# A change to a kernel

A Trainium2 kernel in raw Bass for eight cores. Each change is traced through the code before it is run; then its result is given, and at the end why.

## The inputs

From the reference program:

~~~python
D_MODEL = 2048
BATCH = 2
SEQ = 4096
DEPTH = 1
CHUNK = 64
D_LRU = 1024
LRU_HEADS = 16
LRU_HEAD_DIM = D_LRU // LRU_HEADS
LRU_CONV = 4
LRU_C = 8.0
D_SC = 1024
SC_CONV = 3
D_FF = 5632
FFN_CONV = 3
N_BRANCH = 2
EPS = 1e-6
IN_COLS = 2 * D_LRU + 3 * D_SC + N_BRANCH * D_MODEL
kernel_name = "hybrid_rglru_shortconv_convffn_block"
def setup_inputs(seed: int = 0) -> dict:
    key = jax.random.key(seed)
    ks = jax.random.split(key, 20)
    f32 = jnp.float32
    nrm = lambda k, shp, fan: jax.random.normal(k, shp, f32) * (fan ** -0.5)
    a0 = jax.random.uniform(ks[9], (D_LRU,), f32, 0.9, 0.999)
    return {
        "x": jax.random.normal(ks[0], (BATCH, SEQ, D_MODEL), f32),
        "g_mix": 1.0 + 0.02 * jax.random.normal(ks[1], (D_MODEL,), f32),
        "w_in": nrm(ks[2], (D_MODEL, IN_COLS), D_MODEL),
        "lru_conv_w": nrm(ks[3], (LRU_CONV, D_LRU), LRU_CONV),
        "lru_conv_b": 0.01 * jax.random.normal(ks[4], (D_LRU,), f32),
        "lru_wa": nrm(ks[5], (LRU_HEADS, LRU_HEAD_DIM, LRU_HEAD_DIM), LRU_HEAD_DIM),
        "lru_ba": 0.01 * jax.random.normal(ks[6], (D_LRU,), f32),
        "lru_wx": nrm(ks[7], (LRU_HEADS, LRU_HEAD_DIM, LRU_HEAD_DIM), LRU_HEAD_DIM),
        "lru_bx": 0.01 * jax.random.normal(ks[8], (D_LRU,), f32),
        "lru_lambda": jnp.log(a0) - jnp.log1p(-a0),
        "lru_w_out": nrm(ks[10], (D_LRU, D_MODEL), D_LRU),
        "sc_conv_w": nrm(ks[11], (SC_CONV, D_SC), SC_CONV),
        "sc_w_out": nrm(ks[12], (D_SC, D_MODEL), D_SC),
        "w_o": nrm(ks[13], (D_MODEL, D_MODEL), D_MODEL),
        "g_ffn": 1.0 + 0.02 * jax.random.normal(ks[14], (D_MODEL,), f32),
        "ffn_w_up": nrm(ks[15], (D_MODEL, 2 * D_FF), D_MODEL),
        "ffn_conv_w": nrm(ks[16], (FFN_CONV, 2 * D_FF), FFN_CONV),
        "ffn_w_down": nrm(ks[17], (D_FF, D_MODEL), D_FF),
        "g_final": 1.0 + 0.02 * jax.random.normal(ks[18], (D_MODEL,), f32),
    }
~~~

## The kernel

This version passes the check below. Parts that the changes do not touch are left out, as marked.

~~~python
import numpy as np
from contextlib import ExitStack
import concourse.bass as bass
import concourse.mybir as mybir
from concourse.bass_utils import run_bass_kernel_spmd
F32 = mybir.dt.float32
BF16 = mybir.dt.bfloat16
U8 = mybir.dt.uint8
AF = mybir.ActivationFunctionType
ALU = mybir.AluOpType
D = 2048
KC = 16
NWIN = 3
WM = 1028
W = 1026
HALO = 2
NG = 3
GW = 342
# ... lines 19 to 25 left out
SLAB = 8192
# ... lines 27 to 34 left out
NPAR = P_G1 + 16
NU = 32
NPRE = 24
SC = [("sc", c, p, t) for c in range(8) for p in "cvb" for t in range(3)]
NSTART = 5
# ... lines 40 to 46 stand in the diff
        plan[i][1].append(rest.pop(0))
        if i in (2, 4, 8, 10, 12, 13, 16, 18, 20, 21):
            plan[i][1].append(rest.pop(0))
    assert not rest
    for w in (1, 2):
        plan[8 * w - 2][1].append(("rs", w, 0))
        plan[8 * w - 2][2].append(("rs", w, 1))
    for c in range(8):
        plan[NPRE - 1 + c][2].append(("lg", c, 0))
        plan[NPRE + c][0].append(("lg", c, 1))
# ... lines 57 to 63 stand in the diff
        for p in PLAN[i][s]:
            if p[0] == "sc" and p[2:] == ("b", 0):
                if place == (s if s == 0 or ("sc", p[1], "v", 2) not in PLAN[i][1] else 2):
                    return p[1]
    return None
def piece_bank(p):
    return 6 + PIECE_NO[p] % 2
def evac_count(p):
    if p[0] == "sc":
        return p[2], 3 * p[1] + p[3] + 1
    return p[0], (2 if p[0] == "rs" else 3) * p[1] + p[2] + 1
# ... lines 75 to 88 left out
def result_order():
    order = [(("st0",), ()), (("bc0",), ())]
    def piece(p):
        last = ()
        if p[0] == "sc" and p[3] == 2 and sc_slab(p)[1] == 128:
            last = (sc_slab(p)[0],)
        if p[0] == "lg" and p[2] == 2:
            last = (("in", p[1]),)
        return (p, last)
# ... lines 98 to 105 stand in the diff
        order.append((("gx", i), ()))
        order += [piece(p) for p in PLAN[i][1]]
        if i + 2 < NU:
            order.append((("lx", i + 2), ()))
        order += [piece(p) for p in PLAN[i][2]]
    for j in range(16):
        for br in range(2):
            order.append((("ig", j, br), (("in", 20 + j),) if br == 1 else ()))
            order.append((("op", j, br), (("oc", j // 2),) if j % 2 == 1 and br == 1 else ()))
# ... lines 115 to 138 left out
RESULTS = result_order()
RESULT_NO = {key: n + 1 for n, (key, _) in enumerate(RESULTS)}
# ... lines 141 to 149 left out
def build_program():
    nc = bass.Bass("TRN2", target_bir_lowering=False)
    xw = nc.dram_tensor("xw", [NWIN * 1024, D], F32, kind="ExternalInput").ap()
    xpT_d = nc.dram_tensor("xpT", [NWIN, 128, KC, 1024], F32, kind="ExternalInput").ap()
# ... lines 154 to 160 left out
    gwa_d = nc.dram_tensor("gwa", [128, 8 * 128], F32, kind="ExternalInput").ap()
    gwx_d = nc.dram_tensor("gwx", [128, 8 * 128], F32, kind="ExternalInput").ap()
# ... lines 163 to 165 left out
    with ExitStack() as es:
# ... lines 167 to 169 left out
        def at(name, shape, dt, off):
            return nc.alloc_sbuf_tensor_at(name, shape, dt, offset=off)
        R_A = base0
        R_Z = R_A + 32896
        R_Y = R_Z + 16416
        R_C = R_Y + 16416
        R_D = R_C + 32832
        O_XT, O_RS, O_DG, O_SC = 34880, 43072, 47168, 49216
        D_SIZE = 57472
        R_E = R_D + D_SIZE
# ... lines 180 to 183 left out
        xT = at("xT", [128, 24, 1024], BF16, R_Y)
# ... lines 185 to 189 left out
        xcb = at("xcb", [128, 1024], BF16, R_D + 32832)
        xt = at("xt", [128, D], F32, R_D + O_XT)
        gg = [at("gg%d" % i, [128, W], F32, R_D + O_XT + 4128 * i) for i in range(2)]
        RS = at("RS", [128, 1024], F32, R_D + O_RS)
        wdg = at("wdg", [128, 4, 128], F32, R_D + O_DG)
        sb_c = at("sb_c", [128, WM], F32, R_D + O_SC)
        sb_cv = at("sb_cv", [128, WM], F32, R_D + O_SC + 4128)
        hs = [at("hs%d" % i, [128, W], F32, R_D + O_SC + 4128 * i) for i in range(2)]
        xm_off = [R_D + 4128 * k for k in range(8)] + [R_D + O_SC + 4128 * k for k in range(2)]
        xm_off += [R_Z + 4128 * k for k in range(3)] + [R_E + 3 * SLAB + 8256 + 4128 * k for k in range(3)]
        xm = [at("xm%d" % k, [128, WM], F32, xm_off[k]) for k in range(KC)]
# ... lines 201 to 207 stand in the diff
        h2T = at("h2T", [128, NG, KC, GW], BF16, R_C)
        o = R_D
        sgl = at("sgl", [128, W], F32, o + 16512)
        tm1 = at("tm1", [128, W], F32, o + 20640)
        xs = [at("xs%d" % i, [128, GW], F32, o + i * 1376) for i in range(8)]
        sq = [at("sq%d" % i, [128, GW], F32, o + (8 + i) * 1376) for i in range(2)]
        sacc = [at("sacc%d" % i, [128, 384], F32, o + O_RS + i * 1536) for i in range(2)]
        dg = at("dg", [128, 3, 128], F32, o + O_DG)
        wox = [at("wox%d" % i, [128, SLAB // 2], BF16, o + 24800 + i * SLAB) for i in range(2)]
# ... lines 217 to 225 left out
        gwa = at("gwa_s", [128, 8, 128], BF16, o); o += 2048
        gwx = at("gwx_s", [128, 8, 128], BF16, o); o += 2048
        sm = at("small", [128, 128], F32, o); o += 512
# ... lines 229 to 232 left out
        ps = nc.alloc_psum_tensor("ps", [128, 8, 512], F32)
        def sem(name):
            return es.enter_context(nc.semaphore(name))
        par_in, gw_in, identf_in = sem("par_in"), sem("gw_in"), sem("identf_in")
        slab_in = [sem("slab_in%d" % i) for i in range(NSLOT)]
# ... lines 238 to 244 stand in the diff
        stored = [sem("stored%d" % i) for i in range(TB)]
        result, xT_free = sem("result"), sem("xT_free")
# ... lines 247 to 252 stand in the diff
        gg_out = sem("gg_out")
        scc_out, sca_init = sem("scc_out"), sem("sca_init")
        sig_done = sem("sig_done")
        sq_done, rms_done = sem("sq_done"), sem("rms_done")
# ... lines 257 to 262 stand in the diff
        tap_done, xcb_done, ix_done, u_done, scan_done = sem("tap_done"), sem("xcb_done"), sem("ix_done"), sem("u_done"), sem("scan_done")
        hh_done, state_done, halo_done = sem("hh_done"), sem("state_done"), sem("halo_done")
        ylg_done = sem("ylg_done")
        cv_done, sct_done, z_done = sem("cv_done"), sem("sct_done"), sem("z_done")
        tm_done, pm_done, merged_done = sem("tm_done"), sem("pm_done"), sem("merged_done")
        wo_added, sacc_done, rs2_done, dg_done, h2_done = sem("wo_added"), sem("sacc_done"), sem("rs2_done"), sem("dg_done"), sem("h2_done")
        utap_done, gated_done, dn_added = sem("utap_done"), sem("gated_done"), sem("dn_added")
        fin_added, frs_done, fdg_done, fin_done = sem("fin_added"), sem("frs_done"), sem("fdg_done"), sem("fin_done")
        facc_done = sem("facc_done")
        evac = {"c": scc_out, "v": cv_done, "b": z_done, "rs": rs_out, "lg": gg_out}
        def colp(c0):
            return par[:, c0:c0 + 1]
        def ps3(b0):
            return ps[:, b0:b0 + 3, 0:GW]
        def v3(t_ap):
            return t_ap.rearrange("p (g n) -> p g n", g=NG)
        def v2(t_ap):
# ... lines 280 to 285 stand in the diff
            s = m // 2
            t = slab[SLOT[SLAB_NO[("wo", s)]]] if s < NSLOT else wox[s - NSLOT]
            return t[:, :].rearrange("p (k n) -> p k n", k=16), (m % 2) * 128
        def dn_pair(n):
            return 2 * ((3 + n) % 4)
        def tensor_program(pe):
# ... lines 292 to 301 left out
            def stats(a, b0, nb):
                for b in range(nb):
                    last = pe.matmul(ps[:, b0, b:b + 1], lhsT=a[:, b * 128:(b + 1) * 128], rhs=onesf[:, 0:1], start=True, stop=True)
                last.then_inc(result, 1)
            def spread(b0, nb):
                pe.matmul(ps[:, b0, 0:nb * 128], lhsT=onesf[:, :], rhs=dg[:, 0:nb, :], start=True, stop=True).then_inc(result, 1)
# ... lines 308 to 311 left out
            def piece(p):
                n, bk = PIECE_NO[p], piece_bank(p)
                if n >= 2:
                    name, cnt = evac_count(PIECES[n - 2])
                    pe.wait_ge(evac[name], cnt)
                if p[0] == "rs":
                    pe.wait_ge(wdg_done, 8 * p[1] + 4 * p[2] + 4)
                    pe.matmul(ps[:, bk, :], lhsT=onesf[:, :], rhs=wdg[:, :, :], start=True, stop=True).then_inc(result, 1)
                    return
                if p[0] == "sc":
                    key, w0 = sc_slab(p)
                    c0, c1 = sc_cols(p)
                else:
                    key, w0 = ("in", p[1]), 128
                    c0, c1 = 2 + GW * p[2], 2 + GW * (p[2] + 1)
                wait_slab(key)
                wv = slab_view(key, 16)
                for k in range(KC):
                    last = pe.matmul(ps[:, bk, 0:c1 - c0], lhsT=wv[:, k, w0:w0 + 128], rhs=hT[:, k, c0:c1],
                                     start=(k == 0), stop=(k == KC - 1))
                last.then_inc(result, 1)
            def lx_project(i):
                w, c = i // 8, i % 8
                b0 = lx_bank(i)
                if i == 0:
                    pe.wait_ge(scc_out, 2)
                elif i == 1:
                    pe.wait_ge(scc_out, 3)
                    pe.wait_ge(cv_done, 1)
                elif i < NPRE + 2:
                    pe.wait_ge(lx_scaled, i - 1)
                else:
                    pe.wait_ge(lx_copied, i - 1 - NPRE)
                if w == 0:
                    pe.wait_ge(w_scaled, 16 * (c // 2 + 1))
# ... lines 347 to 355 stand in the diff
                            r_ = xT[:, (16 * w + k) % 24, 512 * h:512 * (h + 1)]
                        else:
                            l_ = slab_view(("in", c), 16)[:, k, 0:128]
                            r_ = hT[:, k, 4 + 512 * h:4 + 512 * (h + 1)]
                        last = pe.matmul(ps[:, b0 + h, :], lhsT=l_, rhs=r_, start=(k == 0), stop=(k == KC - 1))
                    if w < NWIN and c == 7 and k in (3, 7, 11):
                        last.then_inc(xT_free, 1)
                last.then_inc(result, 1)
            def gate_matmul(i, which):
                for g in range(2):
                    last = pe.matmul(ps[:, 4 + g, :], lhsT=(gwa, gwx)[which][:, i % 8, :],
# ... lines 367 to 374 left out
            pe.matmul(ps[:, 6, :], lhsT=onesf[:, :], rhs=dg0[:, 4:8, :], start=True, stop=True)
            pe.wait_ge(mdg_done, 9)
            pe.matmul(ps[:, 7, 0:4], lhsT=onesf[:, :], rhs=dg0[:, 8, 0:4], start=True, stop=True).then_inc(result, 1)
            wait_slab(("in", 8))
            wv0 = slab_view(("in", 8), 16)
            for k in range(KC):
                pe.wait_ge(h_done, k + 1)
                for n in range(NSTART):
                    c0, c1 = sc_cols(SC[n])
                    w0 = sc_slab(SC[n])[1]
                    last = pe.matmul(ps[:, n, 0:c1 - c0], lhsT=wv0[:, k, w0:w0 + 128], rhs=hT[:, k, c0:c1],
# ... lines 386 to 396 stand in the diff
                if i >= 1:
                    pe.wait_ge(tanh_done, 2 * i)
                else:
                    pe.wait_ge(cv_done, 2)
                gate_matmul(i, 0)
                for p in PLAN[i][0]:
                    piece(p)
                pe.wait_ge(tanh_done, 2 * i + 1)
                gate_matmul(i, 1)
                for p in PLAN[i][1]:
                    piece(p)
# ... lines 408 to 539 left out
            for tb in range(TB):
                for m in range(KC):
# ... lines 542 to 544 left out
                    for cl in range(2 * FG):
                        gsrc = gated[(NGRP - 2 + cl // FG) % 2]
                        last = pe.matmul(ps[:, n % 6, 0:TBW], lhsT=wd[cl // 2][:, cl % 2, m * 128:(m + 1) * 128],
# ... lines 548 to 550 left out
                    if tb >= 1 and m == FSTAT_AT:
                        fin_stats(tb - 1)
                    if tb >= 1 and m == FCAST_AT:
                        fin_spread(tb - 1)
            fin_stats(TB - 1)
# ... lines 556 to 581 stand in the diff
                                   scale=colp(P_G1 + kk)).then_inc(w_scaled, 1)
            def sc_acc(c):
                act.wait_ge(cv_done, 3 * c + 3)
                act.activation(out=sb_c[:, 0:W], in_=sb_cv[:, 2:WM], func=AF.Copy,
                               scale=colp(P_SCW + c * 3 + 2)).then_inc(sca_init, 1)
            def read_piece(p, bk=None):
                bk = piece_bank(p) if bk is None else bk
                if p[0] == "sc" and p[2] == "c":
                    act.wait_ge(result, RESULT_NO[p])
                    if p[1] >= 1:
                        act.wait_ge(z_done, 3 * p[1])
                    c0, c1 = T3[p[3]], T3[p[3] + 1]
                    act.activation(out=sb_c[:, c0:c1], in_=ps[:, bk, 0:c1 - c0], func=AF.Copy).then_inc(scc_out, 1)
                elif p[0] == "lg":
                    act.wait_ge(result, RESULT_NO[p])
                    if p[1] >= 2:
                        act.wait_ge(ylg_done, p[1] - 1)
                    act.activation(out=gg[p[1] % 2][:, GW * p[2]:GW * (p[2] + 1)], in_=ps[:, bk, 0:GW],
                                   func=AF.Gelu_apprx_tanh).then_inc(gg_out, 1)
            def lx_copy(i):
                act.wait_ge(result, RESULT_NO[("lx", i)])
                act.wait_ge(scan_done, i - 1)
                act.activation(out=v2(ab[i % 2][:, 3:1027]), in_=ps[:, lx_bank(i):lx_bank(i) + 2, :], func=AF.Copy).then_inc(lx_copied, 1)
            def xc_start(i):
# ... lines 606 to 614 left out
                act.activation(out=xc[i % 2][:, :], in_=ab[i % 2][:, 3:1027], func=AF.Identity,
                               scale=colp(P_CW4 + c * 4 + 3), bias=colp(P_CB + c)).then_inc(xc_init, 1)
            def gate_tanh(i, which):
                act.wait_ge(result, RESULT_NO[(("ga", "gx")[which], i)])
# ... lines 619 to 623 left out
                dst = (rr, ii)[which][i % 2]
                pcol = (56, 64)[which] + i % 8
                act.activation(out=v2(dst[:, :]), in_=ps[:, 4:6, :], func=AF.Tanh,
                               bias=sm[:, pcol:pcol + 1], scale=0.5).then_inc(tanh_done, 1)
            act.wait_ge(par_in, 16)
            act.activation(out=sm[:, 48:56], in_=par[:, P_LAM:P_LAM + 8], func=AF.Exp, scale=-1.0).then_inc(lam_act, 1)
            act.wait_ge(lam_act, 1)
            act.activation(out=sm[:, 48:56], in_=sm[:, 48:56], func=AF.Ln, bias=1.0, scale=1.0).then_inc(lam_act, 1)
            for k in range(KC):
                act.wait_ge(xm_in[k], 16)
                if k >= 3:
                    act.wait_ge(macc_done, k - 2)
                dst = sacc0[:, 0:WM] if k == 0 else sq0[k % 2][:, :]
                act.activation(out=dst, in_=xm[k][:, :], func=AF.Square).then_inc(msq_done, 1)
            act.wait_ge(const_done, 9)
            act.activation(out=sm[:, 122:123], in_=sm[:, 72:73], func=AF.Sqrt)
# ... lines 640 to 661 stand in the diff
                q, c = i % 2, i % 8
                gate_tanh(i, 0)
                if i >= 1:
                    for p in PLAN[i - 1][2]:
                        read_piece(p)
# ... lines 667 to 671 left out
                for p in PLAN[i][0]:
# ... lines 673 to 679 left out
                act.activation(out=ab[q][:, 0:1024], in_=rr[q][:, :], func=AF.Exp, scale=sm[:, 8 + c:9 + c],
                               bias=sm[:, 8 + c:9 + c]).then_inc(a_done, 1)
                act.activation(out=rr[q][:, :], in_=rr[q][:, :], func=AF.Exp, scale=sm[:, c:c + 1],
                               bias=sm[:, c:c + 1]).then_inc(a2_done, 1)
                act.wait_ge(a2_done, i + 1)
                act.activation(out=rr[q][:, :], in_=rr[q][:, :], func=AF.Sqrt, scale=-1.0,
                               bias=1.0).then_inc(root_done, 1)
                if acc_place(i, 2) is not None:
                    sc_acc(acc_place(i, 2))
                for p in PLAN[i][1]:
                    read_piece(p)
                if i + 1 < NPRE:
                    act.activation(out=sm[:, 121:122], in_=sm[:, 72:73], func=AF.Tanh)
                if i < 14:
# ... lines 694 to 704 stand in the diff
                act.wait_ge(result, RESULT_NO[("ig", j, br)])
                if br == 1:
                    act.wait_ge(tm_done, j + 1)
                elif j >= 1:
                    act.wait_ge(merged_done, j)
                act.activation(out=v3(sgl[:, :]), in_=ps3(0), func=AF.Sigmoid).then_inc(sig_done, 1)
            def wo_rms(g):
                act.wait_ge(result, RESULT_NO[("st", g)])
                if g >= 1:
                    act.wait_ge(rs2_done, g)
                act.activation(out=sm[:, 80:83], in_=ps[:, 6, 0:3], func=AF.Sqrt, scale=1.0 / D,
                               bias=sm[:, 72:73]).then_inc(rms_done, 1)
            for g in range(NG):
                for m in range(KC):
                    n = KC * g + m
                    act.wait_ge(wo_added, n + 1)
                    if m == 0:
                        if g >= 2:
                            act.wait_ge(result, RESULT_NO[("st", g - 2)])
                        dst = sacc[g % 2][:, 0:GW]
                    else:
                        if n >= 3:
                            act.wait_ge(sacc_done, (KC - 1) * g + max(m - 2, 0))
                        dst = sq[n % 2][:, :]
                    act.activation(out=dst, in_=xr[:, m, g * GW:(g + 1) * GW], func=AF.Square).then_inc(sq_done, 1)
# ... lines 730 to 732 left out
            for G in range(NGRP):
                for cl in range(FG):
                    u = G * FG + cl
                    for wi in range(2):
                        act.wait_ge(result, RESULT_NO[("up", G, cl, wi)])
# ... lines 738 to 744 left out
                        act.activation(out=v3(upr[wi][:, :]), in_=ps3(3 * wi), func=AF.Copy).then_inc(raw_out, 1)
# ... lines 746 to 748 left out
                        act.activation(out=v3(acc[wi][:, :]), in_=ps3(3 * wi), func=AF.Copy,
                                       scale=colp(pc + 2)).then_inc(acc_out, 1)
# ... lines 751 to 754 left out
            def fin_rms(tb):
                act.wait_ge(result, RESULT_NO[("fst", tb)])
                if tb >= 1:
                    act.wait_ge(frs_done, tb)
                act.activation(out=sm[:, 80:82], in_=ps[:, 6, 0:2], func=AF.Sqrt, scale=1.0 / D,
                               bias=sm[:, 72:73]).then_inc(frms_done, 1)
            for tb in range(TB):
                for m in range(KC):
# ... lines 763 to 766 left out
                    if m == 0:
                        if tb >= 2:
                            act.wait_ge(result, RESULT_NO[("fst", tb - 2)])
                        dst = facc[tb % 2][:, :]
                    else:
                        if n >= 4:
                            act.wait_ge(facc_done, (KC - 1) * tb + max(m - 4, 0))
                        dst = fsq[n % 4][:, :]
                    act.activation(out=dst, in_=xr[:, m, HALO + tb * TBW:HALO + (tb + 1) * TBW],
                                   func=AF.Square).then_inc(fsq_done, 1)
# ... lines 777 to 779 left out
        def vector_program(dve):
            def window_diag(w, h):
                if h == 0:
                    dve.wait_ge(wrms_done, w + 1)
# ... lines 784 to 795 left out
            def sc_taps(c):
                dve.wait_ge(sca_init, c + 1)
                for s, tap in enumerate((1, 0)):
                    if s:
                        dve.wait_ge(sct_done, 2 * c + s)
                    dve.scalar_tensor_tensor(out=sb_c[:, 0:W], in0=sb_cv[:, tap:tap + W],
                                             scalar=colp(P_SCW + c * 3 + tap), in1=sb_c[:, 0:W], op0=ALU.mult,
                                             op1=ALU.add).then_inc(sct_done, 1)
                dve.wait_ge(sct_done, 2 * c + 2)
            def read_piece(p, bk=None):
                bk = piece_bank(p) if bk is None else bk
                if p[0] == "sc" and p[2] == "v":
                    c0, c1 = T3[p[3]], T3[p[3] + 1]
                    dve.wait_ge(result, RESULT_NO[p])
                    dve.wait_ge(scc_out, 3 * p[1] + p[3] + 1)
                    if p[1] >= 1:
                        dve.wait_ge(sca_init, p[1])
                    dve.tensor_tensor(out=sb_cv[:, c0:c1], in0=ps[:, bk, 0:c1 - c0], in1=sb_c[:, c0:c1],
                                      op=ALU.mult).then_inc(cv_done, 1)
                elif p[0] == "sc" and p[2] == "b":
                    if p[3] == 0:
                        sc_taps(p[1])
                    dve.wait_ge(result, RESULT_NO[p])
                    c0, c1 = GW * p[3], GW * (p[3] + 1)
                    dve.tensor_tensor(out=zT[:, p[1], c0:c1], in0=ps[:, bk, 0:GW], in1=sb_c[:, c0:c1],
                                      op=ALU.mult).then_inc(z_done, 1)
                elif p[0] == "rs":
                    dve.wait_ge(result, RESULT_NO[p])
                    dve.tensor_copy(out=RS[:, 512 * p[2]:512 * (p[2] + 1)], in_=ps[:, bk, :]).then_inc(rs_out, 1)
                    if p[2] == 0:
                        window_diag(p[1], 1)
            def lx_scale(i):
                w, c, q = i // 8, i % 8, i % 2
                dve.wait_ge(result, RESULT_NO[("lx", i)])
# ... lines 830 to 838 left out
            def conv(i):
# ... lines 840 to 846 left out
                for s, tap in enumerate((2, 1, 0)):
                    if s:
                        dve.wait_ge(tap_done, 3 * i + s)
                    dve.scalar_tensor_tensor(out=xc[q][:, :], in0=ab[q][:, tap:tap + 1024], scalar=colp(P_CW4 + c * 4 + tap),
                                             in1=xc[q][:, :], op0=ALU.mult, op1=ALU.add).then_inc(tap_done, 1)
                dve.wait_ge(tap_done, 3 * i + 3)
                if i >= 1:
                    dve.wait_ge(result, RESULT_NO[("gx", i - 1)])
                dve.tensor_copy(out=xcb[:, :], in_=xc[q][:, :]).then_inc(xcb_done, 1)
            dve.memset(sm[:, 72:73], EPS).then_inc(const_done, 1)
# ... lines 857 to 859 left out
            dve.memset(sm[:, 16:40], 0.0).then_inc(const_done, 1)
            dve.wait_ge(lam_act, 2)
            dve.tensor_scalar(out=sm[:, 0:8], in0=sm[:, 48:56], scalar1=-8.0, scalar2=None, op0=ALU.mult).then_inc(const_done, 1)
            dve.tensor_scalar(out=sm[:, 8:16], in0=sm[:, 48:56], scalar1=-4.0, scalar2=None, op0=ALU.mult).then_inc(const_done, 1)
            dve.wait_ge(par_in, 16)
            dve.tensor_scalar(out=sm[:, 56:64], in0=par[:, P_BA:P_BA + 8], scalar1=0.5, scalar2=None, op0=ALU.mult).then_inc(const_done, 1)
            dve.tensor_scalar(out=sm[:, 64:72], in0=par[:, P_BX:P_BX + 8], scalar1=0.5, scalar2=None, op0=ALU.mult).then_inc(const_done, 1)
            dve.wait_ge(const_done, 9)
            dve.wait_ge(msq_done, 1)
            for k in range(1, KC):
# ... lines 870 to 872 left out
                dve.tensor_tensor(out=sacc0[:, 0:WM], in0=sacc0[:, 0:WM], in1=sq0[k % 2][:, :], op=ALU.add).then_inc(macc_done, 1)
            dve.wait_ge(identf_in, 16)
            dve.wait_ge(mrms_done, 1)
            dve.reciprocal(out=sm[:, 112:121], in_=sm[:, 96:105]).then_inc(mrs_done, 1)
            dve.wait_ge(mrs_done, 1)
            for b in range(9):
                dve.tensor_scalar(out=dg0[:, b, :], in0=identf[:, :], scalar1=sm[:, 112 + b:113 + b], scalar2=None,
                                  op0=ALU.mult).then_inc(mdg_done, 1)
            dve.wait_ge(result, RESULT_NO[("bc0",)])
            for k in range(KC):
# ... lines 883 to 894 stand in the diff
            for p in PRE[2]:
                read_piece(p)
            for i in range(NU):
                q, k, c = i % 2, i // 8, i % 8
                if i >= 1:
                    for p in PLAN[i - 1][2]:
                        read_piece(p)
# ... lines 902 to 912 left out
                dve.scalar_tensor_tensor(out=ii[q][:, :], in0=ii[q][:, :], scalar=1.0, in1=xc[q][:, :],
                                         op0=ALU.add, op1=ALU.mult).then_inc(ix_done, 1)
# ... lines 915 to 922 left out
                dst = rr[q][:, :] if k < NWIN else hs[q][:, 2:W]
                dve.tensor_tensor_scan(out=dst, data0=ab[q][:, 0:1024], data1=ii[q][:, :],
                                       initial=sm[:, 16 + c:17 + c], op0=ALU.mult, op1=ALU.add).then_inc(scan_done, 1)
# ... lines 926 to 932 left out
                else:
                    dve.wait_ge(hh_done, c + 1)
                    dve.tensor_copy(out=hs[q][:, 0:2], in_=sm[:, 24 + 2 * c:26 + 2 * c]).then_inc(halo_done, 1)
# ... lines 936 to 941 left out
            for j in range(16):
                for br in range(2):
                    dve.wait_ge(result, RESULT_NO[("op", j, br)])
# ... lines 945 to 947 left out
                    else:
# ... lines 949 to 951 left out
                        dve.tensor_tensor(out=merged[:, :, j, :], in0=v3(sgl[:, :]), in1=v3(tm1[:, :]),
                                          op=ALU.add).then_inc(merged_done, 1)
            def wo_sum(g, m):
# ... lines 955 to 959 left out
                dve.tensor_tensor(out=a, in0=a, in1=sq[n % 2][:, :], op=ALU.add).then_inc(sacc_done, 1)
            def wo_diag(g):
                dve.wait_ge(rms_done, g + 1)
                if g >= 1:
                    dve.wait_ge(dg_done, 3 * g)
                    dve.wait_ge(result, RESULT_NO[("bc", g - 1)])
                dve.reciprocal(out=sm[:, 84:87], in_=sm[:, 80:83]).then_inc(rs2_done, 1)
# ... lines 967 to 970 left out
            def wo_norm(g, k):
                if k == 0:
                    dve.wait_ge(result, RESULT_NO[("bc", g)])
                dve.scalar_tensor_tensor(out=h2T[:, g, k, :], in0=xr[:, k, g * GW:(g + 1) * GW], scalar=colp(P_G2 + k),
                                         in1=ps[:, 7, 0:GW], op0=ALU.mult, op1=ALU.mult).then_inc(h2_done, 1)
# ... lines 976 to 993 left out
            def up_tap(u, s, wi):
# ... lines 995 to 1000 left out
                dve.scalar_tensor_tensor(out=acc[wi][:, HALO:W], in0=upr[wi][:, HALO - sh:W - sh],
                                         scalar=colp(pc + tap), in1=acc[wi][:, HALO:W], op0=ALU.mult,
                                         op1=ALU.add).then_inc(utap_done, 1)
            def up_gate(u):
# ... lines 1005 to 1007 left out
                if G >= 2 and cl == 0:
                    dve.wait_ge(result, RESULT_NO[("dn", G - 2, KC - 1)])
                if u == 0:
                    dve.wait_ge(result, RESULT_NO[("wo", NG - 1, KC - 1)])
                dve.tensor_tensor(out=gated[G % 2][:, cl, :], in0=sgf[:, HALO:W], in1=acc[1][:, HALO:W],
                                  op=ALU.mult).then_inc(gated_done, 1)
            for G in range(NGRP):
# ... lines 1015 to 1021 left out
                if down:
                    H, u = G - 1, G * FG + FG - 1
                    for m in range(KC):
                        d0 = dn_pair(m)
                        dve.wait_ge(result, RESULT_NO[("dn", H, m)])
                        if H >= 1:
                            dve.wait_ge(dn_added, 16 * (H - 1) + m + 1)
                        dst = xr[:, m, HALO:W].rearrange("p (b n) -> p b n", b=2)
                        dve.tensor_tensor(out=dst, in0=ps[:, d0:d0 + 2, :], in1=dst, op=ALU.add).then_inc(dn_added, 1)
# ... lines 1031 to 1036 left out
            def fin_diag(tb):
                dve.wait_ge(frms_done, tb + 1)
                if tb >= 1:
                    dve.wait_ge(fdg_done, 2 * tb)
                    dve.wait_ge(result, RESULT_NO[("fbc", tb - 1)])
                dve.reciprocal(out=sm[:, 84:86], in_=sm[:, 80:82]).then_inc(frs_done, 1)
# ... lines 1043 to 1046 left out
            def fin_norm(tb, k):
                if k == 0:
                    dve.wait_ge(result, RESULT_NO[("fbc", tb)])
# ... lines 1050 to 1054 left out
            for tb in range(TB):
                for m in range(KC):
                    n = KC * tb + m
                    dve.wait_ge(result, RESULT_NO[("fn", tb, m)])
                    x3 = xr[:, m, HALO + tb * TBW:HALO + (tb + 1) * TBW]
                    dve.tensor_tensor(out=x3, in0=ps[:, n % 6, 0:TBW], in1=x3, op=ALU.add).then_inc(fin_added, 1)
# ... lines 1061 to 1071 left out
        def gpsimd_program(pool):
            where = {"in": w_inp, "oc": w_oc, "wo": w_o, "up": w_up, "dn": w_dn}
            def load_slab(j):
# ... lines 1075 to 1078 left out
                elif sl >= 2:
                    pool.wait_ge(result, RESULT_NO[("lx", NPRE - 1)])
                pool.dma_start(out=slab[sl][:, :].rearrange("p (a n) -> p a n", a=2),
                               in_=where[key[0]][key[1], :, :].rearrange("p (a n) -> p a n", a=2)).then_inc(slab_in[sl], 16)
            def load_xT(m):
# ... lines 1084 to 1105 stand in the diff
                if SLABS[j] == ("up", 0):
                    pool.wait_ge(ylg_done, 8)
                    for i in range(2):
                        pool.dma_start(out=wox[i][:, :].rearrange("p (a n) -> p a n", a=2),
                                       in_=w_o[NSLOT + i, :, :].rearrange("p (a n) -> p a n", a=2)).then_inc(wox_in[i], 16)
                load_slab(j)
            for tb in range(TB):
                for m in range(1, KC):
# ... lines 1114 to 1118 left out
                    pool.tensor_tensor(out=a, in0=a, in1=fsq[n % 4][:, :], op=ALU.add).then_inc(facc_done, 1)
        def sync_program(sp):
            sp.dma_start(out=par[:, :], in_=par_d[:, :]).then_inc(par_in, 16)
            for k in range(KC):
                sp.dma_start(out=xm[k][:, :], in_=xmT_d[:, k, :]).then_inc(xm_in[k], 16)
            sp.dma_start(out=identf[:, :], in_=id_d[:, :]).then_inc(identf_in, 16)
            def load_weights(h):
                if h >= 2:
                    sp.wait_ge(w_scaled, 8 * (h - 1))
# ... lines 1128 to 1161 stand in the diff
                g, m = n // KC, n % KC
                if n >= 8:
                    sp.wait_ge(wo_added, n - 7)
                    sp.wait_ge(xs_in[n % 8], 16 * (n // 8))
                sp.dma_start(out=xs[n % 8][:, :], in_=xmT_d[:, m, 2 + g * GW:2 + (g + 1) * GW]).then_inc(xs_in[n % 8], 16)
            for tb in range(TB):
                for h in range(4):
                    sp.wait_ge(fin_done, KC * tb + 4 * h + 4)
                    sp.dma_start(out=out_d[:, 4 * h:4 * h + 4, tb * TBW:(tb + 1) * TBW],
                                 in_=xr[:, 4 * h:4 * h + 4, HALO + tb * TBW:HALO + (tb + 1) * TBW]).then_inc(stored[tb], 16)
            for tb in range(TB):
                sp.wait_ge(stored[tb], 64)
# ... lines 1174 to 1181 left out
def _perm_cols(w, order, width=128):
    return np.ascontiguousarray(np.concatenate([w[:, c * width:(c + 1) * width] for c in order], axis=1))
def kernel(x, g_mix, w_in, lru_conv_w, lru_conv_b, lru_wa, lru_ba, lru_wx, lru_bx, lru_lambda,
# ... lines 1185 to 1192 left out
    order = []
# ... lines 1194 to 1219 left out
    gwa, gwx = blkdiag(lru_wa), blkdiag(lru_wx)
# ... lines 1221 to 1260 left out
~~~

## The check

Each version is built for the chip and then run in the instruction-level simulator with its race detector on. The run must end, and the outputs must be finite and agree with the reference within bounds. A version can fail by a data race, a semaphore race, a deadlock, NaN or inf, wrong values, a read of memory that it has not written, or a refusal by the build. The simulator fills memory that was never written with NaN and refuses most reads of bytes that still belong to an earlier tile.

## Change 1, to the kernel above

~~~diff
--- before.py
+++ after.py
@@ -40,7 +40,6 @@
 def piece_plan():
     rest = list(SC[NSTART:])
     pre = [[rest.pop(0) for _ in range(7)], [rest.pop(0) for _ in range(3)], [rest.pop(0) for _ in range(3)]]
-    pre[1] += [("rs", 0, 0), ("rs", 0, 1)]
     plan = [[[], [], []] for _ in range(NU)]
     for i in range(22):
         plan[i][0].append(rest.pop(0))
@@ -57,7 +56,8 @@
         plan[NPRE + c][1].append(("lg", c, 2))
     return pre, plan
 PRE, PLAN = piece_plan()
-PIECES = [p for ps_ in PRE for p in ps_] + [p for u in PLAN for s in u for p in s]
+ROOTS0 = [("rs", 0, 0), ("rs", 0, 1)]
+PIECES = PRE[0] + PRE[1] + ROOTS0 + PRE[2] + [p for u in PLAN for s in u for p in s]
 PIECE_NO = {p: n for n, p in enumerate(PIECES)}
 def acc_place(i, place):
     for s in range(2):
@@ -98,8 +98,9 @@
     order += [piece(p) for p in SC[:NSTART]]
     for s in range(3):
         order += [piece(p) for p in PRE[s]]
-        if s < 2:
-            order.append((("lx", s), ()))
+        if s == 1:
+            order += [(("lx", 0), ()), (("ws",), ()), (("lx", 1), ())]
+            order += [piece(p) for p in ROOTS0]
     for i in range(NU):
         order.append((("ga", i), ()))
         order += [piece(p) for p in PLAN[i][0]]
@@ -201,7 +202,9 @@
         sq0 = [at("sqa%d" % i, [128, WM], F32, R_E + 3 * SLAB + 4128 * i) for i in range(2)]
         dg0 = at("dg0", [128, 9, 128], F32, R_E + 3 * SLAB)
         sacc0 = at("sacc_m", [128, 9 * 128], F32, R_D + O_RS)
-        xt0 = [at("xt0_%d" % i, [128, D], F32, R_D + 8192 * i) for i in range(4)]
+        xf = [at("xf%d" % i, [128, 1024], F32, R_D + (4096 * i if i < 8 else O_XT + 4096 * (i - 8))) for i in range(10)]
+        wsq = [at("wsq%d" % i, [128, 1024], F32, R_E + 3 * SLAB + 4096 * i) for i in range(2)]
+        wacc = at("wacc", [128, 1024], F32, R_D + O_RS)
         wst = [at("wst%d" % i, [128, 8, 256], F32, R_Y + 32768 + 8192 * i) for i in range(2)]
         wlx = at("wlx", [128, 4, KC, 256], BF16, R_E + 2 * SLAB)
         xr = at("xr", [128, KC, W], F32, R_A)
@@ -238,7 +241,7 @@
         xm_in = [sem("xm_in%d" % i) for i in range(KC)]
         xT_in = [sem("xT_in%d" % i) for i in range(6)]
         wst_in = [sem("wst_in%d" % i) for i in range(2)]
-        xt0_in = [sem("xt0_in%d" % i) for i in range(4)]
+        xf_in = [sem("xf_in%d" % i) for i in range(10)]
         xt_in = sem("xt_in")
         xs_in = [sem("xs_in%d" % i) for i in range(8)]
         wox_in = [sem("wox_in%d" % i) for i in range(2)]
@@ -247,6 +250,7 @@
         lam_act = sem("lam_act")
         msq_done, mrms_done = sem("msq_done"), sem("mrms_done")
         w_scaled = sem("w_scaled")
+        wsq_done, odd_cast = sem("wsq_done"), sem("odd_cast")
         ssq, ss2, wrms_done = sem("ssq"), sem("ss2"), sem("wrms_done")
         tanh_done, lx_copied, xc_init = sem("tanh_done"), sem("lx_copied"), sem("xc_init")
         a_done, a2_done, root_done = sem("a_done"), sem("a2_done"), sem("root_done")
@@ -257,6 +261,7 @@
         fsq_done, frms_done = sem("fsq_done"), sem("frms_done")
         raw_out, acc_out, silu_done = sem("raw_out"), sem("acc_out"), sem("silu_done")
         const_done = sem("const_done")
+        wacc_done, even_cast = sem("wacc_done"), sem("even_cast")
         macc_done, mrs_done, mdg_done, h_done = sem("macc_done"), sem("mrs_done"), sem("mdg_done"), sem("h_done")
         wrs_done, wdg_done, rs_out = sem("wrs_done"), sem("wdg_done"), sem("rs_out")
         lx_scaled, lh_in, lh_out = sem("lx_scaled"), sem("lh_in"), sem("lh_out")
@@ -280,6 +285,12 @@
             return t_ap.rearrange("p (g n) -> p g n", g=2)
         def slab_view(key, k):
             return slab[SLOT[SLAB_NO[key]]][:, :].rearrange("p (k n) -> p k n", k=k)
+        def xf_of(k):
+            if k < 2:
+                return 8 + k, 1
+            return (k - 2) % 8, (k - 2) // 8 + 1
+        def xT_use(m):
+            return 1 if m < 10 else 2
         def lx_bank(i):
             return 2 * (i % 2)
         def wo_view(m):
@@ -347,9 +358,14 @@
                 if w == NWIN:
                     wait_slab(("in", c))
                 for k in range(KC):
-                    if w < NWIN and c == 0 and k % 4 == 0:
+                    if i == 0:
+                        if k % 2 == 0:
+                            pe.wait_ge(even_cast, k // 2 + 1)
+                        else:
+                            pe.wait_ge(odd_cast, k // 2 + 1)
+                    elif 1 <= w < NWIN and c == 0 and k % 4 == 0:
                         m = 4 * w + k // 4
-                        pe.wait_ge(xT_in[m % 6], 16 * (m // 6 + 1))
+                        pe.wait_ge(xT_in[m % 6], 16 * xT_use(m))
                     for h in range(2):
                         if w < NWIN:
                             l_ = wlx[:, c // 2, k, (c % 2) * 128:(c % 2) * 128 + 128]
@@ -386,11 +402,15 @@
                                      start=(k == 0), stop=(k == KC - 1))
                     if k == KC - 1:
                         last.then_inc(result, 1)
-            for s in range(3):
-                for p in PRE[s]:
-                    piece(p)
-                if s < 2:
-                    lx_project(s)
+            for p in PRE[0] + PRE[1]:
+                piece(p)
+            lx_project(0)
+            pe.wait_ge(cv_done, 2)
+            pe.wait_ge(wacc_done, KC - 1)
+            stats(wacc, 4, 8)
+            lx_project(1)
+            for p in ROOTS0 + PRE[2]:
+                piece(p)
             pe.wait_ge(gw_in, 32)
             for i in range(NU):
                 pe.wait_ge(xcb_done, i + 1)
@@ -556,26 +576,42 @@
             fin_spread(TB - 1)
         def scalar_program(act):
             def tile_squares(n):
-                w, t = n // 8, n % 8
-                if w == 0:
-                    act.wait_ge(xt0_in[t % 4], 16 * (t // 4 + 1))
-                    tile = xt0[t % 4]
-                else:
-                    act.wait_ge(xt_in, 16 * (n - 7))
-                    tile = xt
-                act.activation(out=tile[:, :], in_=tile[:, :], func=AF.Square, accum_out=sm[:, 40 + t:41 + t]).then_inc(ssq, 1)
+                t = n % 8
+                act.wait_ge(xt_in, 16 * (n - 7))
+                if n == 8:
+                    act.wait_ge(odd_cast, 1)
+                    act.wait_ge(even_cast, 1)
+                    act.wait_ge(wsq_done, 2)
+                act.activation(out=xt[:, :], in_=xt[:, :], func=AF.Square, accum_out=sm[:, 40 + t:41 + t]).then_inc(ssq, 1)
+            def chunk_squares(k):
+                b, use = xf_of(k)
+                act.wait_ge(xf_in[b], 16 * use)
+                if k == 0:
+                    act.wait_ge(result, RESULT_NO[("st0",)])
+                elif k == 1:
+                    act.wait_ge(result, RESULT_NO[("bc0",)])
+                elif k >= 3:
+                    act.wait_ge(wacc_done, k - 2)
+                dst = wacc if k == 0 else wsq[k % 2]
+                act.activation(out=dst[:, :], in_=xf[b][:, :], func=AF.Square).then_inc(wsq_done, 1)
+                if k % 2 == 1:
+                    act.activation(out=xT[:, k, :], in_=xf[b][:, :], func=AF.Copy).then_inc(odd_cast, 1)
+            def first_rms():
+                act.wait_ge(result, RESULT_NO[("ws",)])
+                act.activation(out=sm[:, 88:96], in_=ps[:, 4, 0:8], func=AF.Sqrt, scale=1.0 / D,
+                               bias=sm[:, 72:73]).then_inc(wrms_done, 1)
             def window_rms(w):
-                act.wait_ge(ssq, 8 * w + 8)
-                if w >= 1:
-                    act.wait_ge(wdg_done, 8 * w)
+                act.wait_ge(ssq, 8 * w)
+                act.wait_ge(wdg_done, 8 * w)
                 act.activation(out=sm[:, 104:112], in_=sm[:, 40:48], func=AF.Copy).then_inc(ss2, 1)
-                act.wait_ge(ss2, w + 1)
+                act.wait_ge(ss2, w)
                 act.activation(out=sm[:, 88:96], in_=sm[:, 104:112], func=AF.Sqrt, scale=1.0 / D,
                                bias=sm[:, 72:73]).then_inc(wrms_done, 1)
             def scale_weights(h):
                 act.wait_ge(wst_in[h % 2], 16 * (h // 2 + 1))
                 if h == 2:
                     act.wait_ge(h_done, KC)
+                    act.wait_ge(wacc_done, KC - 1)
                 for k in range(8):
                     kk = 8 * (h % 2) + k
                     act.activation(out=wlx[:, h // 2, kk, :], in_=wst[h % 2][:, k, :], func=AF.Copy,
@@ -640,22 +676,29 @@
             act.wait_ge(result, RESULT_NO[("st0",)])
             act.activation(out=sm[:, 96:105], in_=ps[:, 4, 0:9], func=AF.Sqrt, scale=1.0 / D,
                            bias=sm[:, 72:73]).then_inc(mrms_done, 1)
+            chunk_squares(0)
+            chunk_squares(1)
             scale_weights(0)
             scale_weights(1)
+            for k in range(2, 5):
+                chunk_squares(k)
             for n in range(3):
                 read_piece(SC[n], n)
+            for k in range(5, 7):
+                chunk_squares(k)
             sc_acc(0)
-            for t in range(4):
-                tile_squares(t)
-            for p in PRE[0][4:7]:
+            for k in range(7, 10):
+                chunk_squares(k)
+            for n, p in enumerate(PRE[0][4:7]):
                 read_piece(p)
-            for t in range(4, 8):
-                tile_squares(t)
-            window_rms(0)
+                chunk_squares(10 + n)
+            for k in range(13, KC):
+                chunk_squares(k)
             sc_acc(1)
+            first_rms()
             scale_weights(2)
+            scale_weights(3)
             xc_start(0)
-            scale_weights(3)
             tile_squares(8)
             tile_squares(9)
             for i in range(NU):
@@ -694,11 +737,8 @@
                     tile_squares(10 + i)
                 if i in (5, 13):
                     window_rms((i + 3) // 8)
-                if i == 0:
-                    scale_weights(4)
-                    scale_weights(5)
-                elif i <= 2:
-                    scale_weights(5 + i)
+                if i < 4:
+                    scale_weights(4 + i)
             act.wait_ge(ylg_done, 8)
             for n in range(32):
                 j, br = n // 2, n % 2
@@ -883,12 +923,36 @@
                 dve.scalar_tensor_tensor(out=hT[:, k, :], in0=xm[k][:, :], scalar=colp(P_G1 + k),
                                          in1=ps[:, 5:8, :].rearrange("p b n -> p (b n)")[:, 0:WM], op0=ALU.mult,
                                          op1=ALU.mult).then_inc(h_done, 1)
+            def chunk_sum(k):
+                if k >= 1:
+                    dve.wait_ge(wsq_done, k + 1)
+                    if k >= 2:
+                        dve.wait_ge(wacc_done, k - 1)
+                    dve.tensor_tensor(out=wacc[:, :], in0=wacc[:, :], in1=wsq[k % 2][:, :], op=ALU.add).then_inc(wacc_done, 1)
+                if k % 2 == 0:
+                    b, use = xf_of(k)
+                    dve.wait_ge(xf_in[b], 16 * use)
+                    dve.tensor_copy(out=xT[:, k, :], in_=xf[b][:, :]).then_inc(even_cast, 1)
+            for k in range(3):
+                chunk_sum(k)
             for n in range(3, NSTART):
                 read_piece(SC[n], n)
-            for p in PRE[0] + PRE[1][0:3]:
+            chunk_sum(3)
+            read_piece(PRE[0][0])
+            chunk_sum(4)
+            chunk_sum(5)
+            for n in range(3):
+                read_piece(PRE[0][1 + n])
+                chunk_sum(6 + n)
+            for k in range(9, 11):
+                chunk_sum(k)
+            for n, p in enumerate(PRE[1]):
+                chunk_sum(11 + n)
                 read_piece(p)
+            for k in range(14, KC):
+                chunk_sum(k)
             window_diag(0, 0)
-            for p in PRE[1][3:5]:
+            for p in ROOTS0:
                 read_piece(p)
             lx_scale(0)
             conv(0)
@@ -1084,22 +1148,22 @@
                 w, p = m // 4, m % 4
                 if m in (4, 5):
                     pool.wait_ge(w_scaled, 64)
-                elif m >= 6:
+                else:
                     pw, pp = (m - 6) // 4, (m - 6) % 4
                     if pp < 3:
                         pool.wait_ge(xT_free, 3 * pw + pp + 1)
                     else:
                         pool.wait_ge(result, RESULT_NO[("lx", 8 * pw + 7)])
-                    pool.wait_ge(xT_in[m % 6], 16 * (m // 6))
+                    if xT_use(m) == 2:
+                        pool.wait_ge(xT_in[m % 6], 16)
                 pool.dma_start(out=xT[:, 4 * (m % 6):4 * (m % 6) + 4, :],
                                in_=xpT_d[w, :, 4 * p:4 * p + 4, :]).then_inc(xT_in[m % 6], 16)
-            pool.dma_start(out=gwa[:, :, :].rearrange("p k n -> p (k n)"), in_=gwa_d[:, :]).then_inc(gw_in, 16)
-            pool.dma_start(out=gwx[:, :, :].rearrange("p k n -> p (k n)"), in_=gwx_d[:, :]).then_inc(gw_in, 16)
+            pool.wait_ge(xm_in[11], 16)
             load_slab(0)
             pool.wait_ge(xm_in[KC - 1], 16)
             load_slab(1)
-            for m in range(4):
-                load_xT(m)
+            pool.dma_start(out=gwa[:, :, :].rearrange("p k n -> p (k n)"), in_=gwa_d[:, :]).then_inc(gw_in, 16)
+            pool.dma_start(out=gwx[:, :, :].rearrange("p k n -> p (k n)"), in_=gwx_d[:, :]).then_inc(gw_in, 16)
             for j in range(2, len(SLABS)):
                 for m in XT_BEFORE.get(j, ()):
                     load_xT(m)
@@ -1128,34 +1192,42 @@
                     sp.wait_ge(wst_in[h % 2], 16 * (h // 2))
                 sp.dma_start(out=wst[h % 2][:, :, :].rearrange("p k n -> p (k n)"),
                              in_=w_lx[h // 2, :, 2048 * (h % 2):2048 * (h % 2) + 2048]).then_inc(wst_in[h % 2], 16)
+            def load_chunk(k):
+                b, use = xf_of(k)
+                if use == 2:
+                    sp.wait_ge(wsq_done, k - 7)
+                    if k % 2 == 0:
+                        sp.wait_ge(even_cast, (k - 8) // 2 + 1)
+                    else:
+                        sp.wait_ge(odd_cast, (k - 8) // 2 + 1)
+                    sp.wait_ge(xf_in[b], 16)
+                elif k >= 2:
+                    sp.wait_ge(h_done, b + 1)
+                sp.dma_start(out=xf[b][:, :], in_=xpT_d[0, :, k, :]).then_inc(xf_in[b], 16)
             def load_tile(n):
-                if n < 8:
-                    if n < 4:
-                        sp.wait_ge(h_done, 8)
-                    else:
-                        sp.wait_ge(ssq, n - 3)
-                        sp.wait_ge(xt0_in[n % 4], 16)
-                    sp.dma_start(out=xt0[n % 4][:, :], in_=xw[128 * n:128 * (n + 1), :]).then_inc(xt0_in[n % 4], 16)
+                if n == 8:
+                    sp.wait_ge(wsq_done, 2)
+                    sp.wait_ge(even_cast, 1)
+                    sp.wait_ge(odd_cast, 1)
                 else:
-                    if n > 8:
-                        sp.wait_ge(ssq, n)
-                        sp.wait_ge(xt_in, 16 * (n - 8))
-                    sp.dma_start(out=xt[:, :], in_=xw[128 * n:128 * (n + 1), :]).then_inc(xt_in, 16)
+                    sp.wait_ge(ssq, n - 8)
+                    sp.wait_ge(xt_in, 16 * (n - 8))
+                sp.dma_start(out=xt[:, :], in_=xw[128 * n:128 * (n + 1), :]).then_inc(xt_in, 16)
+            load_chunk(0)
+            load_chunk(1)
             load_weights(0)
             load_weights(1)
-            for n in range(8):
-                load_tile(n)
+            for k in range(2, 10):
+                load_chunk(k)
             load_weights(2)
             load_weights(3)
+            for k in range(10, KC):
+                load_chunk(k)
             load_tile(8)
-            load_weights(4)
-            load_tile(9)
-            load_weights(5)
-            load_tile(10)
-            load_weights(6)
-            load_tile(11)
-            load_weights(7)
-            for n in range(12, 24):
+            for h in range(4, 8):
+                load_weights(h)
+                load_tile(5 + h)
+            for n in range(13, 24):
                 load_tile(n)
             sp.wait_ge(ylg_done, 8)
             for n in range(NG * KC):
~~~

### Trace

1. Inventory, in diff order.
   - `piece_plan`, `PIECES`, `ROOTS0`: the two window-0 "rs" pieces leave `PRE[1]` but keep their place between `PRE[1]` and `PRE[2]`.
   - `result_order`: lx0, ws, lx1, roots follow `PRE[1]`.
   - Buffers: `xt0` goes. `xf` (10 x 4096 B), `wsq` (2), `wacc` arrive.
   - Semaphores: `xf_in`, `wsq_done`, `odd_cast`, `wacc_done`, `even_cast`.
   - Helpers: `xf_of`, `xT_use`.
   - PE: lx0 waits on casts; ws statistics go into bank 4.
   - ACT: `chunk_squares`, `first_rms`, changed window counts, weight scaling at `i < 4`.
   - DVE: `chunk_sum`, interleaved with pieces.
   - Pool: no `load_xT(0..3)`, gate weights later. SP: `load_chunk`, new order.

2. Result numbering. PE issues `PRE[0] + PRE[1]`, `lx_project(0)`, `stats(wacc, 4, 8)`, `lx_project(1)`, `ROOTS0 + PRE[2]`. RESULTS lists the same sequence, and `stats` increments once for ("ws",). Piece numbers are 0-6, 7-9, 10-11, 12-14, so bank parity is unchanged.

3. xf bytes. `xf[b]`, b<8, covers R_D+4096b to +4096, touching xm[b-1] and xm[b] (pitch 4128). `sp.wait_ge(h_done, b + 1)` covers both, b=7 ending at 32768 under xm[7]. xf[8] and xf[9] lie at 34880..43072, outside every xm, so chunks 0 and 1 need no wait.

4. xf reuse. Chunk 10 takes xf[0], use 2, after chunk 2: waits are `wsq_done` 3 and `even_cast` 2 (chunks 0, 2). Chunk 11: `wsq_done` 4, `odd_cast` 2 (1, 3). Chunk 15: `wsq_done` 8, `odd_cast` 4. Both readers of an even chunk are covered. `load_tile(8)` overwrites xf[8..9] after `wsq_done` 2 and one cast of each sort, exactly chunks 0 and 1.

5. wacc shares O_RS with sacc0 and RS. Its first write waits for st0, so sacc0 has been read. RS is written after an rs result, and PE completes the earlier ws matmuls first; the Trainium skill's page "TensorE: Matmul & The Clock Gate" states that matmuls complete in program order. It ends at 47168, where wdg starts.

6. Does wsq collide? It sits at R_E+3*SLAB, on sq0, on dg0 and also on wlx. dg0 is 4608 B, reaching into wsq[1]; k=1 waits for bc0, whose increment is on the last spread. wlx[.,1] is 8192 B at R_E+3*SLAB, the whole of wsq, written by `scale_weights(2)`. That now has `act.wait_ge(wacc_done, KC - 1)`, the last sum's read. wlx[.,0] lies one slab lower, so the early `scale_weights(0)` and `(1)` miss wsq.

7. wsq alternation. k=3 reuses wsq[1] after `wacc_done` 1 (sum of k=1); k=15 after 13. DVE waits `wsq_done` k+1 and `wacc_done` k-1. The total reaches 15 = KC-1.

8. Could ACT and DVE deadlock? ACT: squares 0,1, scales, 2-4 (4 needs `wacc_done` 2, given by sum 2), SC[0..2]. DVE: sums 0-2, v0, v1, sum 3, v2, sums 4,5. Squares 5,6 need 3 and 4; sum 4 needs only square 4. Then `sc_acc(0)` needs `cv_done` 3, already given, and DVE's b0 needs `sca_init` 1. Sums 6, 7, 8 interleave with b0..b2, and squares 7-9 need 5-7. ACT's c0 of channel 1 needs `z_done` 3, given before sum 8. Sum 10 needs square 10, after c0. Sum 11 and v0 need c1 and square 11; sum 12 needs c2. Last trip: square 15 needs `wacc_done` 13, sum 15 needs `wsq_done` 16. No cycle on these two.

9. PE in that stretch. Piece 2 waits `cv_done` 3, piece 5 `z_done` 3, piece 8 `scc_out` 6, piece 9 `cv_done` 4: all produced in step 8. lx0 then needs 8 even and 8 odd casts (chunks 14, 15) and `w_scaled` 16. ws needs `wacc_done` 15. None depends on a later PE result.

10. Then `sc_acc(1)` has `cv_done` 6, `first_rms` waits ws, `window_diag(0, 0)` waits `wrms_done` 1, and the roots wait `wdg_done` 4 and 8. Pieces 10 and 11 wait `cv_done` 5 and 6. PRE[2] waits `rs_out` 1 and 2. Order holds.

11. Bank 4. It last held SC[4], read by DVE as v1: `pe.wait_ge(cv_done, 2)` closes that. Is `first_rms` finished before `gate_matmul(0, 0)` writes bank 4? `pe.wait_ge(xcb_done, 1)` follows DVE's `window_diag(0, 0)`, which waited `wrms_done` 1. Ordered. lx0 uses banks 0,1 (`scc_out` 2), lx1 banks 2,3 (`scc_out` 3, `cv_done` 1).

12. xT. Casts fill chunks 0..15; wst starts at R_Y+32768, chunk 16. The DMAs are now m=4..11: slots 4,5,0,1,2,3 first use, 10 and 11 second, as `xT_use` says. m=6 overwrites chunks 0-3 after `xT_free` 1, on PE's c=7 read. lx1..lx7 read the casts PE already awaited. Which slab each m precedes is in the left-out `XT_BEFORE`.

13. Does moving `w_scaled` 64 from i=2 to i=3 stall anything? lx(4), in PE trip 2, needs 48, given in ACT trip 1; lx(6), in trip 4, needs 64, given in trip 3. Pool's m=4,5 wait 64. A slab holds six pieces; slab 5 starts at piece 30, in trip 5. If m=4 preceded slab 4 (piece 24, trip 2) this would block, but the deciding table is unseen, and m=4 is only needed by lx(8) in trip 6.

14. SP tail. `load_weights(6)` waits 40, given in ACT trip 0; tile 11 waits `ssq` 3, also trip 0; ACT trip 1 needs tile 11. `load_weights(7)` waits 48 (trip 1), tile 12 `ssq` 4 (trip 1), needed in trip 2. Tile n waits `ssq` n-8. `window_rms(1)` at i=5 follows tile 15: `ssq` 8. `ss2` 1 matches.

15. Values. `stats` gives token p of block b at column b, the layout of the former tile sums, over 16x128 = 2048 channels, from the same xpT that lx0 multiplies. The ws matmuls take fp32 operands, as st0 does. Working buffers in R_D that replace xf[0..7] follow lx0 and the 16th square, waited for on DVE.

16. Forecast. No fault is met on the printed lines. The riskiest new access is the wlx write over wsq, closed by the `wacc_done` wait at `h == 2`; the residual doubt is the unseen `XT_BEFORE` against the later `w_scaled` 64. A pass is expected.

Verdict before the run: it passes the check (chance of passing: 85 in 100).

### Result

The version passed the check. It also gave the right result on a Trainium2 chip.

## Why change 1 passed

A near version deadlocked:

~~~text
DeadlockException: Deadlock detected!
simulate(): machine quiescent with 5 timeline(s) still parked — deadlock:
  Core 0: DVE waits for ACT, ACT waits for DVE.
  Core 0: DVE is stuck at I-14995 (EventSemaphore, just before kernel.py:852): scc_out (Sem176) is 0 and must be >= 1. ACT I-12931 (Activation, kernel.py:630) would add 1, but comes 4 instructions after I-12927, where ACT is stuck; 23 more instructions would add to it.
[cut]
~~~

From that version to this one:

~~~diff
--- before.py
+++ after.py
@@ -681,9 +681,10 @@
             scale_weights(0)
             scale_weights(1)
-            for k in range(2, 6):
+            for k in range(2, 5):
                 chunk_squares(k)
             for n in range(3):
                 read_piece(SC[n], n)
-            chunk_squares(6)
+            for k in range(5, 7):
+                chunk_squares(k)
             sc_acc(0)
             for k in range(7, 10):
~~~

The tight place is the startup handoff between ACT and DVE. From k = 3, `chunk_squares(k)` on ACT waits `wacc_done` k-2, which `chunk_sum` on DVE raises. DVE runs `chunk_sum(0)` to `chunk_sum(2)`, leaving `wacc_done` at 2, then `read_piece(SC[3], 3)`, which waits `scc_out` 1. Only ACT's `read_piece(SC[0], 0)` gives that count.

ACT may therefore run at most square 4 (`wacc_done` 2) before the pieces. `for k in range(2, 5):` stops exactly there, and squares 5 and 6 follow the three reads. By then DVE can pass v0 and v1, do sum 3 (which frees square 5), then v2 and sum 4 (which frees square 6).

The near version had `range(2, 6)`. Square 5 waited `wacc_done` 3, raised by sum 3, which sits behind v0 on DVE; v0 waited on a copy behind square 5 on ACT. The message fits: DVE at `scc_out` 0 needing 1, and the ACT copy I-12931 four instructions after I-12927. Counting back: copy, wait for its result, odd cast, square 5, its `wacc_done` wait. The message does not name ACT's semaphore, but it says that ACT waits for DVE, and in `chunk_squares(5)` the only wait on DVE is the `wacc_done` wait on which the count lands.

The rule comes from the code: each engine's program is in order, and a wait holds all that follows it.

The trace in hindsight. Step 8 decided it: "2-4 (4 needs wacc_done 2, given by sum 2)", then the three reads, is the order whose loss deadlocked the near version. Step 16 ranked the wlx write over wsq as riskiest instead.

False words:
- Step 8, "sum 4 needs only square 4": `chunk_sum(4)` waits `wsq_done` 5 and `wacc_done` 3, and its cast waits `xf_in[2]` at 16.
- Step 13, "m=4 is only needed by lx(8)": lx 8 to 15 read those chunks, and `load_xT(10)` waits `xT_in[4]` at 16.

- Step 6, "the whole of wsq, written by `scale_weights(2)`": with `kk = 8 * (h % 2) + k`, `scale_weights(2)` writes only the first 4096 B, over `wsq[0]`; `scale_weights(3)` writes the half over `wsq[1]`, behind the same wait in ACT's order.

None of these moves the finding. Step 13's six pieces per slab and the order around `XT_BEFORE`, and step 15's last sentence, rested on left-out lines. The pass settles the `w_scaled` 64 doubt for the simulator; the chip run gave the right result.

To carry over. When two in-order engines interleave a two-buffer square-and-sum chain with pieces they hand each other, find the last square that the sums issued before the other engine's first piece wait can release, and check that no later square stands ahead of the piece that ends that wait.
